# A change to a kernel

A Trainium2 kernel in Tile. Each change is traced through the code before it is run; then its result is given, and at the end why.

## The inputs

From the reference program:

~~~python
D_MODEL = 1024
BATCH = 1
SEQ = 256
DEPTH = 2
CHUNK = 64
D_POOL = D_MODEL // 4
POOL_WINDOWS = (2, 4, 8, 16)
N_POOL_GROUPS = len(POOL_WINDOWS)
POOL_GROUP = D_POOL // N_POOL_GROUPS
D_GMLP = 3 * D_MODEL // 8
GMLP_HEADS = 4
GMLP_HEAD_DIM = D_GMLP // GMLP_HEADS
GMLP_BLOCK = 128
D_CONV = D_MODEL - D_POOL - D_GMLP
CONV_WIDTH = 31
D_MIX = D_POOL + D_GMLP + D_CONV
D_IN = D_POOL + 2 * D_GMLP + 2 * D_CONV
D_FF = 2816
N_EXPERTS = 8
TOP_K = 2
D_FF_EXPERT = 3584
N_DENSE = (DEPTH + 1) // 2
N_MOE = DEPTH // 2
EPS = 1e-6
HEAD_DIM = 64
SWA_Q_HEADS = 8
SWA_KV_HEADS = 2
SWA_G = SWA_Q_HEADS // SWA_KV_HEADS
DSA_Q_HEADS = 8
DSA_KV_HEADS = 1
DSA_G = DSA_Q_HEADS // DSA_KV_HEADS
IDX_HEADS = 8
IDX_DIM = 32
TOPK_MAX = 256
WINDOW = 128
BLOCK = 128
ROPE_THETA = 10000.0
PLE_DIM = 256
MIX_WIDTH = (SWA_Q_HEADS + DSA_Q_HEADS) * HEAD_DIM
D_FF_2 = -(-(8 * D_MODEL) // (3 * 256)) * 256
DN_ALPHA = (2 * DEPTH) ** 0.25
DN_BETA = (8 * DEPTH) ** -0.25
LN_EPS = 1e-5
def setup_inputs(seed=0):
    out = dict(first_inputs(seed))
    for name, value in second_inputs(seed + 1).items():
        if name != "x":
            out[name + "_2"] = value
    return out
def setup_inputs(seed=0):
    import zlib
    import numpy as np
    out = dict(_drawn_inputs(seed))
    spreads = {}
    factors = {'attn_sinks_2': 8.0, 'idx_k_g_2': 8.0, 'idx_k_b_2': 8.0}
    for name, (base, spread) in spreads.items():
        noise = np.random.default_rng([zlib.crc32(name.encode()), seed]).standard_normal(out[name].shape)
        drawn = base * np.exp(spread * noise) if base else spread * noise
        out[name] = __import__('jax').numpy.asarray(drawn.astype(out[name].dtype))
    for name, factor in factors.items():
        out[name] = (out[name] * factor).astype(out[name].dtype)
    return out
~~~

## The kernel

This version passes the check below. Parts that the changes do not touch are left out, as marked.

~~~python
import numpy as np
from contextlib import ExitStack
import concourse.bass as bass
import concourse.tile as tile
from concourse import mybir
F32 = mybir.dt.float32
F32R = mybir.dt.float32r
BF16 = mybir.dt.bfloat16
I32 = mybir.dt.int32
AF = mybir.ActivationFunctionType
ALU = mybir.AluOpType
AX = mybir.AxisListType
T = 256
D = 1024
KD = 8
CH = 2048
NP = 12
FF = 2816
NFF = FF // 256
EXPERTS = 8
FE = 3584
NE = FE // 512
DEPTH = 2
WIN_OUT = (424, 512, 256, 512)
HEADS_A = (0, 4, 1, 5, 2, 6, 3, 7)
RMS_EPS = 1e-6
LN_EPS = 1e-5
ALPHA = float((2 * DEPTH) ** 0.25)
NEG = -1e30
# ... lines 30 to 32 left out
MAGIC = 12582912.0
def _ws(w, groups):
    k, n = w.shape
    t = w.reshape(k // 128, 128, n // 128, 128)
    return np.stack([
        np.concatenate([t[:, :, g, :].transpose(1, 0, 2) for g in grp], axis=2).reshape(128, -1)
        for grp in groups
    ])
def _ts(w, kt):
    k, n = w.shape
    return np.ascontiguousarray(
        w.reshape(k // (128 * kt), kt, 128, n).transpose(0, 2, 1, 3).reshape(-1, 128, kt * n))
def _cols(v):
    return v.reshape(-1, 128).T
def prep(i):
# ... lines 48 to 68 left out
    m["fd"] = _ts(a["ffn_wd"][0], 2)
    moe = np.empty((EXPERTS, NE, 6, 128, CH), np.float32)
    for s, nm in ((0, "moe_wg"), (2, "moe_wu")):
        w = a[nm][0].reshape(EXPERTS, 2, 4, 128, NE, 512)
        moe[:, :, s:s + 2] = w.transpose(0, 4, 1, 3, 2, 5).reshape(EXPERTS, NE, 2, 128, CH)
    w = a["moe_wd"][0].reshape(EXPERTS, NE, 2, 2, 128, D)
    moe[:, :, 4:6] = w.transpose(0, 1, 2, 4, 3, 5).reshape(EXPERTS, NE, 2, 128, CH)
    m["moe"] = moe.reshape(EXPERTS * NE * 6, 128, CH)
    m["router"] = np.ascontiguousarray(a["moe_router"][0].reshape(8, 128, 8).transpose(1, 0, 2).reshape(128, 64))
    cuts = np.cumsum([512, 128, 128, 512, 64, 64, 256, 32])
    for l in range(DEPTH):
# ... lines 80 to 90 left out
        m[f"gd{l}"] = _ts(a["w_down_2"][l], 2)
        pg = a["w_pg_2"][l]
        m[f"pg{l}"] = np.concatenate([_ts(pg[:, :512], 4), _ts(pg[:, 512:], 4)])
        m[f"pp{l}"] = _ts(a["w_pp_2"][l], 2)
        m[f"pT{l}"] = np.ascontiguousarray(a["p_2"][l, 0].reshape(256, 2, 128).transpose(2, 1, 0).reshape(128, 512))
    m["rows"] = np.concatenate(
        [a["norm1_g"][0], a["norm2_g"][0], a["norm1_g"][1], a["norm2_g"][1], a["final_g"],
         a["ln_in_g_2"], a["ln_in_b_2"]]
        + [a[n][l] for l in range(DEPTH) for n in ("ln1_g_2", "ln1_b_2", "ln2_g_2", "ln2_b_2")]
    ).reshape(15, D)
    m["small"] = np.concatenate(
        [a[n][l] for l in range(DEPTH) for n in ("gm_norm_g",)]
        + [a["attn_sinks_2"][l] for l in range(DEPTH)]
        + [a[n][l] for l in range(DEPTH) for n in ("idx_k_g_2", "idx_k_b_2")]).reshape(1, -1)
    m["pos"] = np.ascontiguousarray(a["positions_2"].reshape(2, 128).T)
    f = np.float32
    ident = np.eye(128, dtype=f)
# ... lines 108 to 121 left out
C_ID, C_CAUS, C_PREV, C_WIN, C_INV, C_IOTA, C_TRI = 0, 128, 256, 512, 544, 576, 832
ROW = {n: i for i, n in enumerate(
    ["n10", "n20", "n11", "n21", "final", "lnig", "lnib"]
    + [f"{n}{l}" for l in range(DEPTH) for n in ("ln1g", "ln1b", "ln2g", "ln2b")])}
class Net:
    def __init__(self, tc, I, out, ctx, stop=None):
        self.tc, self.nc, self.I, self.out, self.stop = tc, tc.nc, I, out, stop
        nc = self.nc
        P = lambda n, b, **k: ctx.enter_context(tc.tile_pool(name=n, bufs=b, **k))
        self.raws = P("raws", 4)
        self.whs = P("whs", 4)
        self.wls = P("wls", 4)
        self.cp = P("cp", 1)
        self.bcp = P("bcp", 2)
        self.st = P("st", 4)
        self.xs = P("xs", 2)
        self.act = P("act", 1)
        self.acc = P("acc", 4, space=bass.MemoryType.PSUM)
        self.wps = P("wps", 4, space=bass.MemoryType.PSUM)
        self.alt = 0
        cpt = lambda shape, dt, n: self.cp.tile(shape, dt, tag=n, name=n)
        self.x = cpt([128, 2, D], F32, "x")
        self.const = cpt([128, 960], F32, "const")
        self.ident = cpt([128, 128], F32, "ident")
        self.mhalf = cpt([128, 2], F32, "mhalf")
        self.small = cpt([128, 912], F32, "small")
        self.identr = cpt([128, 128], F32R, "identr")
        self.identb = cpt([128, 128], BF16, "identb")
        self.maskb = cpt([128, 256], BF16, "maskb")
        self.tri = cpt([128, 256], BF16, "tri")
        nc.vector.memset(self.mhalf, -0.5)
        self.after = ()
        for h in range(2):
            nc.sync.dma_start(self.x[:, 0, h * 512:h * 512 + 512], I["x"][0][:, h * 512:h * 512 + 512])
        self.first_row = self.row("n10")
        nc.sync.dma_start(self.ident, I["const"][:, C_ID:C_ID + 128])
        nc.sync.dma_start(self.x[:, 1], I["x"][1])
    def load_small(self):
        nc = self.nc
        nc.scalar.dma_start(self.const, self.I["const"])
        nc.vector.tensor_copy(self.identr, self.ident)
        nc.scalar.dma_start(self.small, self.I["small"].to_broadcast([128, 912]))
        nc.vector.tensor_copy(self.tri[:, :128], self.const[:, C_TRI:C_TRI + 128])
        nc.vector.memset(self.tri[:, 128:], 1.0)
        nc.vector.tensor_copy(self.identb, self.ident)
        nc.vector.tensor_copy(self.maskb, self.const[:, C_PREV:C_PREV + 256])
    def load(self, src):
        F = src.shape[-1]
        raw = self.raws.tile([128, CH], F32, tag="raw", name="raw")
        self.nc.sync.dma_start(raw[:, :F], src)
        return raw[:, :F]
    def split(self, raw):
        nc = self.nc
        F = raw.shape[-1]
        h = self.whs.tile([128, CH], F32R, tag="wh", name="wh")
        lo = self.wls.tile([128, CH], F32R, tag="wl", name="wl")
        with ExitStack() as e:
            for i in self.after:
                e.enter_context(self.tc.issue_after(i.ins))
            nc.scalar.activation(h[:, :F], raw, AF.Copy)
            nc.vector.tensor_tensor(lo[:, :F], raw, h[:, :F].bitcast(F32), op=ALU.subtract)
        return h[:, :F], lo[:, :F]
    def wchunk(self, src, cols):
        h, lo = self.split(self.load(src))
        v = lambda t: t.rearrange("p (k c) -> p k c", c=cols)
        return v(h), v(lo)
    def mm3(self, ps, a, b, start, stop):
        mm = self.nc.tensor.matmul
        mm(ps, a[0], b[0], start=start, stop=False)
        mm(ps, a[0], b[1], start=False, stop=False)
        mm(ps, a[1], b[0], start=False, stop=stop)
    def ws(self, ps, w, c0, xt, k0=0, first=True, last=True):
        n = w[0].shape[1]
        for k in range(n):
            self.mm3(ps, [t[:, k, c0:c0 + 128] for t in w], [t[:, k0 + k] for t in xt],
                     first and k == 0, last and k == n - 1)
    def tsm(self, ps, w, c0, n, xt, blk, k0, first, last, ks=None):
        kk = range(w[0].shape[1]) if ks is None else ks
        for j, k in enumerate(kk):
            self.mm3(ps, [t[:, k0 + k, blk * 128:blk * 128 + 128] for t in xt],
                     [t[:, k, c0:c0 + n] for t in w],
                     first and j == 0, last and j == len(kk) - 1)
    def pw(self):
        return self.wps.tile([128, 512], F32, tag="w", name="w")
    def pacc(self):
        return self.acc.tile([128, 512], F32, tag="acc", name="acc")
    def row(self, n):
        t = self.bcp.tile([128, D], F32, tag="row", name="row")
        i = ROW[n]
        self.nc.scalar.dma_start(t, self.I["rows"][i:i + 1, :].to_broadcast([128, D]))
        return t
    def hl(self, H, L, ps, scale=None, bias=None):
        nc = self.nc
        if scale is None and bias is None:
            i = nc.scalar.activation(H, ps, AF.Copy)
            j = nc.vector.tensor_tensor(L, ps, H.bitcast(F32), op=ALU.subtract)
        elif scale is not None:
            i = nc.scalar.activation(H, ps, AF.Copy, scale=scale)
            j = nc.vector.scalar_tensor_tensor(L, ps, scale, H.bitcast(F32), op0=ALU.mult, op1=ALU.subtract)
        else:
            i = nc.scalar.activation(H, ps, AF.Identity, bias=bias)
            j = nc.vector.scalar_tensor_tensor(L, ps, bias, H.bitcast(F32), op0=ALU.add, op1=ALU.subtract)
        return i, j
    def to_fm(self, src, xt, blk, kts):
        nc = self.nc
        for g in range(0, len(kts), 4):
            n = min(4, len(kts) - g)
            ps = self.pw()
            for j in range(n):
                nc.tensor.transpose(ps[:, j * 128:(j + 1) * 128], src[:, (g + j) * 128:(g + j + 1) * 128], self.ident)
            sl = (slice(None), slice(kts[g], kts[g] + n), slice(blk * 128, blk * 128 + 128))
            r = self.hl(xt[0][sl], xt[1][sl], ps[:, :n * 128].rearrange("p (k t) -> p k t", t=128))
        return r
    def new_xt(self):
        return (self.act.tile([128, KD, T], F32R, tag="xtH", name="xtH"),
                self.act.tile([128, KD, T], F32R, tag="xtL", name="xtL"))
    def rstd(self, var, eps):
        nc = self.nc
        v = self.st.tile([128, 1], F32, tag="ve", name="ve")
        nc.vector.tensor_scalar(v, var, eps, None, op0=ALU.add)
        r = self.st.tile([128, 1], F32, tag="rs", name="rs")
        nc.gpsimd.tensor_tensor(r, v, self.mhalf[:, :1], op=ALU.pow)
        return r
    def rms(self, src, g, out=None):
        nc = self.nc
        xs = self.xs.tile([128, D], F32, tag="xs", name="xs")
        ss = self.st.tile([128, 2], F32, tag="ss", name="ss")
        for h in range(2):
            s = slice(h * 512, h * 512 + 512)
            nc.scalar.activation(xs[:, s], src[:, s], AF.Square, scale=1.0 / 32.0, accum_out=ss[:, h:h + 1])
        ms = self.st.tile([128, 1], F32, tag="ms", name="ms")
        nc.vector.tensor_tensor(ms, ss[:, 0:1], ss[:, 1:2], op=ALU.add)
        r = self.rstd(ms, RMS_EPS)
        for h in range(2):
            s = slice(h * 512, h * 512 + 512)
            nc.vector.scalar_tensor_tensor((xs if out is None else out)[:, s], src[:, s], r, g[:, s], op0=ALU.mult, op1=ALU.mult)
        return xs
    def stats(self, src, n):
        nc = self.nc
        q = -(-n // 512)
        bs = self.st.tile([128, q, 6], F32, tag="bs", name="bs")
        for j in range(q):
            nc.vector.bn_stats(bs[:, j], src[:, j * 512:min(n, j * 512 + 512)])
        mv = self.st.tile([128, 2], F32, tag="mv", name="mv")
        nc.vector.bn_aggr(mv, bs)
        return mv
    def ln(self, src, g, b, out):
        nc = self.nc
        mv = self.stats(src, D)
        r = self.rstd(mv[:, 1:2], LN_EPS)
        t = self.xs.tile([128, D], F32, tag="xs", name="xs")
        for h in range(2):
            s = slice(h * 512, h * 512 + 512)
            nc.vector.scalar_tensor_tensor(t[:, s], src[:, s], mv[:, 0:1], g[:, s], op0=ALU.subtract, op1=ALU.mult)
            nc.vector.scalar_tensor_tensor(out[:, s], t[:, s], r, b[:, s], op0=ALU.mult, op1=ALU.add)
        return out
    def dump(self, name, ap):
        if self.stop == name:
            self.nc.sync.dma_start(self.out, ap)
            return True
        return False
    def mixers(self, l, xt, norm):
        nc, tc, I = self.nc, self.tc, self.I
        with tc.tile_pool(name=f"mx{l}", bufs=1) as mp, tc.tile_pool(name=f"mx2{l}", bufs=2) as mp2:
            cols = mp.tile([128, 111], F32, tag="cols", name="cols")
            gws = mp.tile([128, 4, 128], F32, tag="gws", name="gws")
            pwt = mp.tile([128, 2, 128], F32, tag="pwt", name="pwt")
            hc = mp.tile([128, 3, 286], F32, tag="hc", name="hc")
            ca = mp.tile([128, 3, 256], F32, tag="ca", name="ca")
            yt = (mp.tile([128, KD, T], F32R, tag="yH", name="yH"), mp.tile([128, KD, T], F32R, tag="yL", name="yL"))
            av = mp.tile([128, 2, 16 + T], F32, tag="av", name="av")
            u = mp.tile([128, 2, 384], F32, tag="u", name="u")
            vn = mp.tile([128, 2, 384], F32, tag="vn", name="vn")
            norm(0)
            nc.scalar.dma_start(cols, I[f"cols{l}"])
            dw = lambda c, k: cols[:, c * 31 + k:c * 31 + k + 1]
            col = lambda base, c: cols[:, base + c:base + c + 1]
            gm_g = self.small[:, 384 * l:384 * l + 384]
            wv = []
            def v_part(b):
                if not b:
                    wv[:] = [self.wchunk(I[f"wv{l}"][c], 384) for c in range(2)]
                ps = self.pw()
                for c in range(2):
                    self.tsm(ps[:, :384], wv[c], 0, 384, xt, b, 4 * c, c == 0, c == 1)
                sq = mp2.tile([128, 384], F32, tag="tmp", name="sq")
                ss = self.st.tile([128, 1], F32, tag="ms", name="ms")
                nc.scalar.activation(sq, ps[:, :384], AF.Square, scale=float(384 ** -0.5), accum_out=ss)
                r = self.rstd(ss, RMS_EPS)
                nc.vector.scalar_tensor_tensor(vn[:, b], ps[:, :384], r, gm_g, op0=ALU.mult, op1=ALU.mult)
# ... lines 312 to 322 left out
            def tap(c, k):
                if k == 30:
                    nc.vector.tensor_scalar(ca[:, c], hc[:, c, 30:286], dw(c, 30), col(93, c), op0=ALU.mult, op1=ALU.add)
                else:
                    nc.vector.scalar_tensor_tensor(ca[:, c], hc[:, c, k:k + 256], dw(c, k), ca[:, c], op0=ALU.mult, op1=ALU.add)
            def fill(n):
                for _ in range(n):
                    cs = [c for c in left if left[c]]
                    if not cs:
                        return
                    c = max(cs, key=lambda c: len(left[c]) - 3 * (c == fill.last))
                    fill.last = c
                    tap(c, left[c].pop(0))
            fill.last = None
            def pe_taps(c):
                ps = pst[c // 2][:, (c % 2) * 256:(c % 2) * 256 + 256]
                for k in range(NP):
                    d = mp2.tile([128, 128], F32, tag="dg", name="dg", bufs=4)
                    nc.scalar.activation(d, self.ident, AF.Copy, scale=dw(c, k))
                    nc.tensor.matmul(ps, d, hc[:, c, k:k + 256], start=k == 0, stop=k == NP - 1)
                nc.vector.tensor_tensor(ca[:, c], ca[:, c], ps, op=ALU.add)
            def glu(c, w):
                ps = self.pw()
                for j in range(2):
                    self.ws(ps[:, j * 256:j * 256 + 256], w, j * 128, xt)
                if c == 3:
                    nc.scalar.activation(av[:, :, 16:], ps.rearrange("p (j t) -> p j t", j=2), AF.Copy)
                    return
                th = mp2.tile([128, 512], F32, tag="tmp", name="th")
                nc.scalar.activation(th[:, :256], ps[:, :256], AF.Tanh, scale=0.5)
                nc.scalar.activation(th[:, 256:], ps[:, 256:], AF.Copy, scale=0.5)
                nc.vector.scalar_tensor_tensor(hc[:, c, 30:286], th[:, :256], 1.0, th[:, 256:], op0=ALU.add, op1=ALU.mult)
                left[c] = list(range(30, NP - 1, -1))
# ... lines 356 to 378 left out
            for b in range(2):
# ... lines 380 to 382 left out
                yb = mp2.tile([128, 384], F32, tag="tmp", name="yb")
# ... lines 384 to 390 left out
            py = mp.tile([128, 2, T], F32, tag="py", name="py")
            s2 = mp.tile([128, 2, 16 + T], F32, tag="s2", name="s2")
            s4 = mp.tile([128, 2, 16 + T], F32, tag="s4", name="s4")
            E = nc.gpsimd
# ... lines 395 to 398 left out
            s8 = mp.tile([128, 16 + T], F32, tag="s8", name="s8")
            E.memset(s8[:, 0:16], 0.0)
            E.tensor_tensor(s8[:, 16:], s4[:, 1, 16:], s4[:, 1, 12:12 + T], op=ALU.add)
            s16 = mp.tile([128, T], F32, tag="s16", name="s16")
# ... lines 403 to 416 left out
            sw = mp.tile([128, 3, T], F32, tag="sw", name="sw")
            st = (mp.tile([128, 3, T], F32R, tag="sH", name="sH"), mp.tile([128, 3, T], F32R, tag="sL", name="sL"))
            wpw = self.wchunk(I[f"wpw{l}"][0], 384)
            for b in range(2):
# ... lines 421 to 426 left out
                nt = mp2.tile([128, 384], F32, tag="tmp", name="nt")
# ... lines 428 to 435 left out
            def out_part(c, ks, first, last):
                for b in range(2):
                    for h in range(2):
                        self.tsm(acc[b][h], wo[c], h * 512, 512, yt, b, 2 * c, first, last, ks=ks)
# ... lines 440 to 455 left out
    def ffn(self, nm, xt, first_ts=False, after=()):
        nc, I = self.nc, self.I
        acc = [[self.pacc() for _ in range(2)] for _ in range(2)]
        pend = None
        def down(b, i, hd, wd):
            for h in range(2):
                self.tsm(acc[b][h], wd, h * 512, 512, hd, b, 0, i == 0, i == NFF - 1)
        for i in range(NFF):
            s = self.fh.tile([128, 512], F32, tag="fs", name="fs")
            hd = (self.fh.tile([128, 2, T], F32R, tag="fH", name="fH"), self.fh.tile([128, 2, T], F32R, tag="fL", name="fL"))
# ... lines 466 to 489 left out
            if i:
                self.after = ()
            if pend:
                down(0, *pend)
                if i < NFF - 1:
                    down(1, *pend)
            last, pend = pend, (i, hd, wd)
        down(0, *pend)
        down(1, *last)
        down(1, *pend)
        return acc
    def dense(self):
        nc, tc = self.nc, self.tc
        g = self.row("n20")
        xt = self.new_xt()
        for b in range(2):
            last = self.to_fm(self.rms(self.x[:, b], g), xt, b, list(range(8)))
        with tc.tile_pool(name="fh1", bufs=2) as self.fh:
            acc = self.ffn(("fg", "fu", "fd"), xt, True, last)
            for b in range(2):
                for h in range(2):
                    s = slice(h * 512, h * 512 + 512)
                    nc.vector.tensor_tensor(self.x[:, b, s], self.x[:, b, s], acc[b][h], op=ALU.add)
    def route(self, rp, g):
        nc, I = self.nc, self.I
        hT = (self.act.tile([128, 2, D], F32R, tag="xtH", name="hTH"), self.act.tile([128, 2, D], F32R, tag="xtL", name="hTL"))
        rt = rp.tile([128, 8, 8], F32, tag="rt", name="rt")
        nc.scalar.dma_start(rt, I["router"].rearrange("p (k e) -> p k e", k=8))
        gate = rp.tile([128, 2, 8], F32, tag="gate", name="gate")
        mask = rp.tile([128, 2, 8], BF16, tag="mask", name="mask")
        pos = rp.tile([128, 2, 8], F32, tag="pos", name="pos")
        m2 = rp.tile([128, 2, 8], F32, tag="m2", name="m2")
        nc.vector.memset(m2, 3e38)
        for b in range(2):
            h = self.rms(self.x[:, b], g)
            xT = self.xg.tile([128, 8, 128], F32, tag="xg", name="xTf")
            for q in range(2):
                ps = self.pw()
                for j in range(4):
                    nc.tensor.transpose(ps[:, j * 128:j * 128 + 128], h[:, (4 * q + j) * 128:(4 * q + j) * 128 + 128], self.ident)
                o = xT[:, 4 * q:4 * q + 4].rearrange("p k t -> p (k t)")
                if q:
                    nc.vector.tensor_copy(o, ps)
                else:
                    nc.scalar.activation(o, ps, AF.Copy)
            ps = self.pw()
            for k in range(8):
                nc.tensor.matmul(ps[0:8, 0:128], rt[:, k], xT[:, k], start=k == 0, stop=k == 7)
            lT = rp.tile([8, 128], F32, tag="lT", name="lT")
            nc.vector.tensor_copy(lT, ps[0:8, 0:128])
            nc.tensor.transpose(ps[:, 128:136], lT, self.ident[0:8, 0:8])
            lg = rp.tile([128, 8], F32, tag="lg", name="lg")
            nc.vector.tensor_copy(lg, ps[:, 128:136])
            nc.scalar.activation(hT[0][:, b], h, AF.Copy)
            m8 = rp.tile([128, 8], F32, tag="m8", name="m8")
            nc.vector.max(m8, lg)
            nc.vector.tensor_copy(m2[:, b, 0:2], m8[:, 0:2])
            rest = rp.tile([128, 8], F32, tag="rest", name="rest")
            nc.vector.match_replace(rest, m2[:, b], lg, -3e38)
            mk = rp.tile([128, 8], F32, tag="mk", name="mk")
            nc.vector.tensor_tensor(mk, rest, lg, op=ALU.not_equal)
            nc.vector.tensor_copy(mask[:, b], mk)
            ps2 = self.pw()
            for j in range(b):
                nc.tensor.matmul(ps2[:, 0:8], self.tri[:, 128:256], mask[:, j], start=j == 0, stop=False)
            nc.tensor.matmul(ps2[:, 0:8], self.tri[:, 0:128], mask[:, b], start=b == 0, stop=True)
            nc.vector.tensor_scalar(pos[:, b], mk, -1e4, 1e4, op0=ALU.mult, op1=ALU.add)
            nc.vector.tensor_tensor(pos[:, b], pos[:, b], ps2[:, 0:8], op=ALU.add)
            nc.vector.tensor_tensor(hT[1][:, b], h, hT[0][:, b].bitcast(F32), op=ALU.subtract)
            nm = rp.tile([128, 1], F32, tag="nm", name="nm")
            nc.vector.tensor_scalar(nm, m8[:, 0:1], -1.0, None, op0=ALU.mult)
            nc.scalar.activation(lg, lg, AF.Exp, bias=nm)
            nc.vector.tensor_tensor(lg, lg, mk, op=ALU.mult)
            sm = rp.tile([128, 1], F32, tag="sm", name="sm")
            nc.vector.tensor_reduce(sm, lg, axis=AX.X, op=ALU.add)
            nc.vector.reciprocal(sm, sm)
            nc.vector.tensor_scalar(gate[:, b], lg, sm, None, op0=ALU.mult)
        ps = self.pw()
        for b in range(2):
            nc.tensor.matmul(ps[:, 0:8], self.tri[:, 128:256], mask[:, b], start=b == 0, stop=b == 1)
        cnt = rp.tile([1, 2], F32, tag="cnt", name="cnt")
        nc.vector.tensor_reduce(cnt[:, 0:1], ps[0:1, 0:8], axis=AX.X, op=ALU.max)
        cnti = rp.tile([1, 1], I32, tag="cnti", name="cnti")
        nc.vector.tensor_copy(cnti, cnt[:, 0:1])
        return hT, gate, pos, cnti
    def one_hot(self, pos, es, base):
        nc = self.nc
        n = len(es)
        S = self.sp.tile([128, 2, n, 128], F32R, tag="S", name="S")
        iota = self.const[:, C_IOTA + base:C_IOTA + base + 128]
        for b in range(2):
            for j, e in enumerate(es):
                nc.vector.tensor_scalar(S[:, b, j], iota, pos[:, b, e], None, op0=ALU.is_equal)
        ST = []
        for j in range(n):
            ps = self.wps.tile([128, 2, 128], F32R, tag="w", name="sT")
            for b in range(2):
                nc.tensor.transpose(ps[:, b], S[:, b, j], self.identr)
            t = self.sp.tile([128, 2, 128], F32R, tag="ST", name="ST", bufs=4)
            nc.scalar.activation(t, ps.bitcast(F32), AF.Copy)
            ST.append(t)
        return S, ST
    def gather(self, hT, S):
        nc = self.nc
        n = S.shape[2] * 128
        xg = self.xg.tile([128, 2, 8, n], F32R, tag="xg", name="xg")
        for k in range(8):
            ps = self.pw()
            for i in range(2):
                for b in range(2):
                    nc.tensor.matmul(ps[:, i * n:i * n + n], hT[i][:, b, k * 128:k * 128 + 128],
                                     S[:, b].rearrange("p j s -> p (j s)"), start=b == 0, stop=b == 1)
            o = xg[:, :, k, :]
            v = ps[:, :2 * n].rearrange("p (i s) -> p i s", i=2)
            if k % 4 == 3:
                nc.vector.tensor_copy(o, v)
            else:
                nc.scalar.activation(o, v, AF.Copy)
        return xg
    def expert(self, src, xg, j, ST, gate):
        nc = self.nc
        xt = [xg[:, i] for i in range(2)]
        sl = slice(j * 128, j * 128 + 128)
        acc = [self.pacc() for _ in range(2)]
        def up(i, s):
            ps = self.pw()
            for c in range(2):
                w = self.wchunk(src(i * 6 + s + c), 512)
                for k in range(4):
                    self.mm3(ps, [t[:, 4 * c + k, sl] for t in xt], [t[:, k] for t in w],
                             c == 0 and k == 0, c == 1 and k == 3)
            return ps
        def turn(sg):
            ps = self.pw()
            for m in range(4):
                nc.tensor.transpose(ps[:, m * 128:m * 128 + 128], sg[:, m * 128:m * 128 + 128], self.ident)
            hd = [self.fh.tile([128, 4, 128], F32R, tag=t, name=t) for t in ("fH", "fL")]
            self.hl(hd[0], hd[1], ps.rearrange("p (m t) -> p m t", m=4))
            return hd
        def down(i, hd):
            for c in range(2):
                wd = self.wchunk(src(i * 6 + 4 + c), D)
                for h in range(2):
                    for k in range(2):
                        self.mm3(acc[h], [t[:, 2 * c + k] for t in hd], [t[:, k, h * 512:h * 512 + 512] for t in wd],
                                 i == 0 and c == 0 and k == 0, i == NE - 1 and c == 1 and k == 1)
        sg = None
        for i in range(NE):
            pg = up(i, 0)
            sn = self.fh.tile([128, 512], F32, tag="fs", name="fs")
            nc.scalar.activation(sn, pg, AF.Silu)
            hd = turn(sg) if i else None
            pu = up(i, 2)
            nc.vector.tensor_tensor(sn, pu, sn, op=ALU.mult)
            if i:
                down(i - 1, hd)
            sg = sn
        down(NE - 1, turn(sg))
        y = [self.xs.tile([128, D], F32R, tag="xs", name=t) for t in ("yH", "yL")]
        for h in range(2):
            s = slice(h * 512, h * 512 + 512)
            self.hl(y[0][:, s], y[1][:, s], acc[h])
        for b in range(2):
            for h in range(2):
                s = slice(h * 512, h * 512 + 512)
                ps = self.pw()
                for i in range(2):
                    nc.tensor.matmul(ps, ST[:, b], y[i][:, s], start=i == 0, stop=i == 1)
                nc.vector.scalar_tensor_tensor(self.x[:, b, s], ps, gate(b), self.x[:, b, s], op0=ALU.mult, op1=ALU.add)
    def moe(self):
        nc, tc, I = self.nc, self.tc, self.I
        g, fin = self.row("n21"), self.row("final")
        with tc.tile_pool(name="rp", bufs=1) as rp, tc.tile_pool(name="xg", bufs=2) as self.xg, \
                tc.tile_pool(name="sp", bufs=2) as self.sp, tc.tile_pool(name="fh2", bufs=2) as self.fh:
            hT, gate, pos, cnti = self.route(rp, g)
            nxt = None
            for p in range(EXPERTS // 2):
                es = [slice(2 * p, 2 * p + 1), slice(2 * p + 1, 2 * p + 2)]
                if nxt is None:
                    S, ST = self.one_hot(pos, es, 0)
                    nxt = (self.gather(hT, S), ST)
                xg, ST = nxt
                for j in range(2):
                    e = 2 * p + j
                    if j == 1 and p < EXPERTS // 2 - 1:
                        S, ST2 = self.one_hot(pos, [slice(e + 1, e + 2), slice(e + 2, e + 3)], 0)
                        nxt = (self.gather(hT, S), ST2)
                    elif j == 1:
                        lnio = self.xg.tile([128, 2, D], F32, tag="xg", name="lnio")
                        for i, n in enumerate(("lnig", "lnib")):
                            nc.scalar.dma_start(lnio[:, i], I["rows"][ROW[n]:ROW[n] + 1, :].to_broadcast([128, D]))
                    self.expert(lambda c, e=e: I["moe"][e * NE * 6 + c], xg, j, ST[j], lambda b, e=e: gate[:, b, e:e + 1])
            most = nc.values_load(cnti[0:1, 0:1], min_val=0, max_val=T)
            with tc.If(most > 128):
                with tc.For_i(0, EXPERTS, 1) as e:
                    S, ST = self.one_hot(pos, [bass.ds(e, 1)], 128)
                    xg = self.gather(hT, S)
                    self.expert(lambda c: I["moe"][bass.ds(e * (NE * 6) + c, 1)].rearrange("o p c -> p (o c)"),
                                xg, 0, ST[0], lambda b: gate[:, b, bass.ds(e, 1)])
            if self.done("moe"):
                return
            self.w_h1 = [self.wchunk(I["h10"][c], 424) for c in range(2)]
            self.middle(fin, lnio[:, 0], lnio[:, 1])
    def middle(self, fin, g, o):
        for b in range(2):
            self.rms(self.x[:, b], fin, self.x[:, b])
            self.ln(self.x[:, b], g, o, self.x[:, b])
    def rope_tables(self):
        nc = self.nc
        pos = self.cp.tile([128, 2], I32, tag="pos", name="pos")
        nc.scalar.dma_start(pos, self.I["pos"])
        pf = self.st.tile([128, 2], F32, tag="pf", name="pf")
        nc.vector.tensor_copy(pf, pos)
        self.cos = self.cp.tile([128, 2, 32], F32, tag="cos", name="cos")
        self.sin = self.cp.tile([128, 2, 32], F32, tag="sin", name="sin")
        half_pi = self.st.tile([128, 1], F32, tag="hp", name="hp")
        nc.vector.memset(half_pi, float(np.pi / 2))
        t = lambda n: self.st.tile([128, 2, 32], F32, tag=n, name=n, bufs=1)
# ... lines 708 to 711 left out
        nc.vector.tensor_scalar(k, k, -MAGIC, None, op0=ALU.add)
        src = ang
        for c in (TWO_PI_1, TWO_PI_2, TWO_PI_3):
            nc.vector.scalar_tensor_tensor(r, k, -c, src, op0=ALU.mult, op1=ALU.add)
            src = r
        nc.vector.tensor_scalar(r, r, 3.1415925, -3.1415925, op0=ALU.min, op1=ALU.max)
        nc.scalar.activation(self.sin, r, AF.Sin)
        nc.vector.scalar_tensor_tensor(r, r, -1.0, r, op0=ALU.mult, op1=ALU.max)
        nc.scalar.activation(self.cos, r, AF.Sin, scale=-1.0, bias=half_pi)
    def rope(self, out, src, n, d, b):
        nc = self.nc
        h = d // 2
        st = 32 // h
        v = lambda t: t.rearrange("p (n s h) -> p n s h", n=n, s=2)
        cs = self.cos[:, b, ::st].unsqueeze(1)
        sn = self.sin[:, b, ::st].unsqueeze(1).to_broadcast([128, n, h])
        t = self.ap.tile([128, 512], F32, tag="rl", name="rt")[:, :n * d]
        s4, o4, t4 = v(src), v(out), v(t)
        for i in range(2):
            nc.vector.tensor_tensor(o4[:, :, i], s4[:, :, i], cs.to_broadcast([128, n, h]), op=ALU.mult)
            nc.vector.tensor_tensor(t4[:, :, i], s4[:, :, 1 - i], sn, op=ALU.mult)
        nc.vector.tensor_tensor(o4[:, :, 0], o4[:, :, 0], t4[:, :, 0], op=ALU.subtract)
        nc.vector.tensor_tensor(o4[:, :, 1], o4[:, :, 1], t4[:, :, 1], op=ALU.add)
    def turn(self, out, src, n, b):
        nc = self.nc
        ps = self.pw()
        for j in range(n):
            nc.tensor.transpose(ps[:, j * 128:j * 128 + 128], src[:, j * 128:j * 128 + 128], self.ident)
        nc.scalar.activation(out[:, :, b * 128:b * 128 + 128], ps[:, :n * 128].rearrange("p (n t) -> p n t", n=n), AF.Copy)
    def scores(self, qT, kT, b, M, sinks):
# ... lines 742 to 744 left out
        S = self.ap.tile([128, 8, 256], F32, tag="S", name="S")
        st = lambda n: self.st.tile([128, 8], F32, tag=n, name=n)
        mx, sm, nm, rc = st("mx"), st("sm"), st("nm"), st("rc")
        banks = []
        for g in range(0, 4, nh):
            ps = [self.pacc() for _ in range(2)]
            for hf in range(2):
                nc.tensor.matmul(ps[hf], self.identb, M.unsqueeze(1).to_broadcast([128, nh, nk]), start=True, stop=False)
            for j in range(nh):
                for hf in range(2):
                    r = slice(64 * hf, 64 * hf + 64)
                    nc.tensor.matmul(ps[hf][:, j * nk:j * nk + nk], qT[r, g + j, b * 128:b * 128 + 128], kT[r, 0, 0:nk],
                                     start=False, stop=j == nh - 1)
            for hf in range(2):
# ... lines 759 to 761 left out
                banks.append((h0, v))
        if sinks is not None:
            nc.vector.scalar_tensor_tensor(mx, mx, 0.125, sinks, op0=ALU.mult, op1=ALU.max)
            nc.vector.tensor_scalar(nm, mx, -1.0, None, op0=ALU.mult)
        else:
            nc.vector.tensor_scalar(nm, mx, -0.125, None, op0=ALU.mult)
        for h0, v in banks:
            for j in range(nh):
                h = h0 + j
                nc.scalar.activation(S[:, h, :nk], v[:, j], AF.Exp, bias=nm[:, h:h + 1], scale=0.125, accum_out=sm[:, h:h + 1])
        if sinks is not None:
            es = st("es")
            nc.vector.tensor_tensor(es, sinks, nm, op=ALU.add)
            nc.scalar.activation(es, es, AF.Exp)
            nc.vector.tensor_tensor(sm, sm, es, op=ALU.add)
        nc.vector.reciprocal(rc, sm)
        return S, rc
    def values(self, kind, S, rc, v, b, mix):
        nc = self.nc
        nk = 128 * (b + 1)
        po = self.pw()
        for hf in range(2):
            for j in range(4):
                h = 4 * hf + j
                nc.vector.tensor_scalar(S[:, h, :nk], S[:, h, :nk], rc[:, h:h + 1], None, op0=ALU.mult)
            pT = self.ap.tile([128, 2, 512], F32, tag="pT", name="pT")
            for t in range(b + 1):
                ps = self.pw()
                for j in range(4):
                    nc.tensor.transpose(ps[:, j * 128:j * 128 + 128], S[:, 4 * hf + j, t * 128:t * 128 + 128], self.ident)
                if t:
                    nc.vector.tensor_copy(pT[:, t], ps)
                else:
                    nc.scalar.activation(pT[:, t], ps, AF.Copy)
            for t in range(b + 1):
                nc.tensor.matmul(po[64 * hf:64 * hf + 64, :], v[hf][:, t], pT[:, t], start=t == 0, stop=t == b)
        sl = (slice(None), slice(4 * kind, 4 * kind + 4), slice(b * 128, b * 128 + 128))
        self.hl(mix[0][sl], mix[1][sl], po.rearrange("p (j t) -> p j t", j=4))
    def proj(self, nm, widths, xt, ws=None):
        ws = ws or [self.wchunk(self.I[nm][c], widths) for c in range(self.I[nm].shape[0])]
        kt = 8 // len(ws)
        ps = [self.pw() for _ in range(2)]
        for b in range(2):
            for c, w in enumerate(ws):
                self.tsm(ps[b][:, :widths], w, 0, widths, xt, b, c * kt, c == 0, c == len(ws) - 1)
        return ps
    def select(self, qT, kT, wi, b, idx):
# ... lines 809 to 818 left out
        for q in range(4):
            rl = ap.tile([128, 512], F32, tag="rl", name="rl")
# ... lines 821 to 829 left out
        w = ap.tile([128, 256], F32, tag="wk", name="wk", bufs=1)[:, :nk]
        cur = a
        for _ in range(8):
            m8 = self.st.tile([128, 8], F32, tag="m8", name="m8")
# ... lines 834 to 837 left out
        m = ap.tile([128, 256], BF16, tag="md", name="md")[:, :nk]
# ... lines 839 to 842 left out
    def gate_part(self, l, base):
        nc = self.nc
        pT = self.ap.tile([128, 512], F32, tag="rl", name="pTr")
        nc.scalar.dma_start(pT, self.I[f"pT{l}"])
        pt = [self.ap.tile([128, 2, T], F32R, tag="ro", name=t) for t in ("pH", "pL")]
        self.hl(pt[0], pt[1], pT.rearrange("p (k t) -> p k t", k=2))
        w = self.wchunk(self.I[f"pp{l}"][0], D)
        for b in range(2):
            for h in range(2):
                ps = self.pw()
                self.tsm(ps, w, h * 512, 512, pt, b, 0, True, True)
                nc.scalar.activation(base[:, b, h * 512:h * 512 + 512], ps, AF.Copy, scale=0.5)
    def attention(self, l, xt, base):
        nc = self.nc
        ap = self.ap
        one = lambda shape, n: ap.tile(shape, F32, tag=n, name=n, bufs=1)
# ... lines 859 to 863 left out
        ro = lambda n: ap.tile([128, 512], F32, tag="ro", name=n)
        ps = self.proj(f"h1{l}", 424, xt, self.w_h1)
        self.gate_part(l, base)
        self.after = ()
        for b in range(2):
# ... lines 869 to 872 left out
            kn = self.st.tile([128, 32], F32, tag="kn", name="kn", bufs=2)
# ... lines 874 to 887 left out
        ps = self.proj(f"h3{l}", 256, xt)
# ... lines 889 to 893 left out
        ps = self.proj(f"h4{l}", 512, xt)
# ... lines 895 to 902 left out
        ps = self.proj(f"h2{l}", 512, xt)
# ... lines 904 to 912 left out
        acc = [[self.pacc() for _ in range(2)] for _ in range(2)]
# ... lines 914 to 926 left out
    def add_norm(self, src, scale, acc, g, o, out):
        nc = self.nc
        pre = self.xs.tile([128, D], F32, tag="xs", name="pre")
        bs = self.st.tile([128, 2, 6], F32, tag="bs", name="bs")
# ... lines 931 to 937 left out
        mv = self.st.tile([128, 2], F32, tag="mv", name="mv")
# ... lines 939 to 944 left out
    def hybrid(self, l, xt):
        nc, tc, I = self.nc, self.tc, self.I
        with tc.tile_pool(name=f"pl{l}", bufs=1) as pl:
            base = pl.tile([128, 2, D], F32, tag="base", name="base")
            g, o = self.row(f"ln1g{l}"), self.row(f"ln1b{l}")
            with tc.tile_pool(name=f"ap{l}", bufs=2) as self.ap:
# ... lines 951 to 956 left out
            with tc.tile_pool(name=f"fh{l + 3}", bufs=2) as self.fh:
                for h in range(2):
                    s = slice(h * 512, h * 512 + 512)
                    ws = w0 if h == 0 else [self.wchunk(I[f"pg{l}"][2 * h + c], 512) for c in range(2)]
                    for b in range(2):
# ... lines 962 to 964 left out
                        th = self.fh.tile([128, 512], F32, tag="fs", name="th")
# ... lines 966 to 977 left out
    def block2(self):
        self.rope_tables()
        for l in range(DEPTH):
            xt = self.new_xt()
            for b in range(2):
                self.after = self.to_fm(self.x[:, b], xt, b, list(range(8)))
            self.hybrid(l, xt)
            if self.done(f"hyb{l}"):
                return
    def done(self, name):
        if self.stop != name:
            return False
        for b in range(2):
            self.nc.sync.dma_start(self.out[b * 128:b * 128 + 128, :], self.x[:, b])
        return True
# ... lines 993 to 996 left out
            def norm(b):
                self.last = self.to_fm(self.rms(self.x[:, b], g), xt, b, list(range(8)))
                if l == 0 and b == 0:
                    self.load_small()
# ... lines 1001 to 1012 left out
def build(tc, I, out, stop=None):
    with ExitStack() as ctx:
        n = Net(tc, I, out, ctx, stop)
        if n.block1():
            return
        n.block2()
OUTS = [((1, T, D), "float32")]
def kernel(**inputs):
    import concourse.bacc as bacc
    from concourse.bass_utils import run_bass_kernel_spmd
    nc = bacc.Bacc("TRN2", target_bir_lowering=False, num_devices=1)
    arrays = prep(inputs)
    I = {n: nc.dram_tensor(n, a.shape, mybir.dt.from_np(a.dtype), kind="ExternalInput").ap() for n, a in arrays.items()}
    out = nc.dram_tensor("out", (T, D), F32, kind="ExternalOutput").ap()
    with tile.TileContext(nc) as tc:
        build(tc, I, out)
    r = run_bass_kernel_spmd(nc, [arrays], core_ids=[0])
    return r.results[0]["out"].reshape(1, T, D)
~~~

## The check

Each version is built for the chip and then run in the instruction-level simulator with its race detector on. The run must end, and the outputs must be finite and agree with the reference within bounds. A version can fail by a data race, a semaphore race, a deadlock, NaN or inf, wrong values, a read of memory that it has not written, or a refusal by the build. The simulator fills memory that was never written with NaN and refuses most reads of bytes that still belong to an earlier tile. Tile gives a tile its slot at its first write; tiles of one tag take their slots in the order in which the code first writes them, while other ready work may be reordered; a deadlock over slots is found when the kernel is built. The race detector takes semaphore waits and drains, with what follows from them, as order. Queue order serves between TensorE's matmuls and transposes, except in the row-tile case below; on another engine it does not order a compute instruction's write after an earlier compute instruction's read, whatever the distance. It also counts as data races, when nothing orders them, two engines on one PSUM bank and 32-partition quadrant, reads included; two matmuls from different row tiles of one tiling mode into one bank and quadrant; and two Pool instructions in which different Q7 cores both read or both write the same 16 partitions, the cores being counted from each operand's start partition. A wait on an engine's compute instruction covers its earlier compute instructions. Most reads of SBUF or PSUM bytes last written under another tensor's name are refused, padding included.

## Change 1, to the kernel above

~~~diff
--- before.py
+++ after.py
@@ -606,17 +606,16 @@
             else:
                 nc.scalar.activation(o, v, AF.Copy)
         return xg
-    def expert(self, src, xg, j, ST, gate):
-        nc = self.nc
-        xt = [xg[:, i] for i in range(2)]
-        sl = slice(j * 128, j * 128 + 128)
-        acc = [self.pacc() for _ in range(2)]
-        def up(i, s):
+    def experts(self, jobs):
+        nc = self.nc
+        pend = None
+        def up(job, i, s):
+            src, xg, j, _, _ = job
             ps = self.pw()
             for c in range(2):
                 w = self.wchunk(src(i * 6 + s + c), 512)
                 for k in range(4):
-                    self.mm3(ps, [t[:, 4 * c + k, sl] for t in xt], [t[:, k] for t in w],
+                    self.mm3(ps, [xg[:, q, 4 * c + k, j * 128:j * 128 + 128] for q in range(2)], [t[:, k] for t in w],
                              c == 0 and k == 0, c == 1 and k == 3)
             return ps
         def turn(sg):
@@ -626,69 +625,72 @@
             hd = [self.fh.tile([128, 4, 128], F32R, tag=t, name=t) for t in ("fH", "fL")]
             self.hl(hd[0], hd[1], ps.rearrange("p (m t) -> p m t", m=4))
             return hd
-        def down(i, hd):
+        def down(job, i, acc, hd):
             for c in range(2):
-                wd = self.wchunk(src(i * 6 + 4 + c), D)
+                wd = self.wchunk(job[0](i * 6 + 4 + c), D)
                 for h in range(2):
                     for k in range(2):
                         self.mm3(acc[h], [t[:, 2 * c + k] for t in hd], [t[:, k, h * 512:h * 512 + 512] for t in wd],
                                  i == 0 and c == 0 and k == 0, i == NE - 1 and c == 1 and k == 1)
-        sg = None
-        for i in range(NE):
-            pg = up(i, 0)
-            sn = self.fh.tile([128, 512], F32, tag="fs", name="fs")
-            nc.scalar.activation(sn, pg, AF.Silu)
-            hd = turn(sg) if i else None
-            pu = up(i, 2)
-            nc.vector.tensor_tensor(sn, pu, sn, op=ALU.mult)
-            if i:
-                down(i - 1, hd)
-            sg = sn
-        down(NE - 1, turn(sg))
-        y = [self.xs.tile([128, D], F32R, tag="xs", name=t) for t in ("yH", "yL")]
-        for h in range(2):
-            s = slice(h * 512, h * 512 + 512)
-            self.hl(y[0][:, s], y[1][:, s], acc[h])
-        for b in range(2):
+            if i < NE - 1:
+                return
+            y = [self.xs.tile([128, D], F32R, tag="xs", name=t) for t in ("yH", "yL")]
             for h in range(2):
                 s = slice(h * 512, h * 512 + 512)
-                ps = self.pw()
-                for i in range(2):
-                    nc.tensor.matmul(ps, ST[:, b], y[i][:, s], start=i == 0, stop=i == 1)
-                nc.vector.scalar_tensor_tensor(self.x[:, b, s], ps, gate(b), self.x[:, b, s], op0=ALU.mult, op1=ALU.add)
+                self.hl(y[0][:, s], y[1][:, s], acc[h])
+            _, _, _, ST, gate = job
+            for b in range(2):
+                for h in range(2):
+                    s = slice(h * 512, h * 512 + 512)
+                    ps = self.pw()
+                    for q in range(2):
+                        nc.tensor.matmul(ps, ST[:, b], y[q][:, s], start=q == 0, stop=q == 1)
+                    nc.vector.scalar_tensor_tensor(self.x[:, b, s], ps, gate(b), self.x[:, b, s], op0=ALU.mult, op1=ALU.add)
+        for job in jobs:
+            acc = [self.pacc() for _ in range(2)]
+            for i in range(NE):
+                pg = up(job, i, 0)
+                sn = self.fh.tile([128, 512], F32, tag="fs", name="fs")
+                nc.scalar.activation(sn, pg, AF.Silu)
+                hd = turn(pend[3]) if pend else None
+                pu = up(job, i, 2)
+                nc.vector.tensor_tensor(sn, pu, sn, op=ALU.mult)
+                if pend:
+                    down(*pend[:3], hd)
+                pend = (job, i, acc, sn)
+        down(*pend[:3], turn(pend[3]))
     def moe(self):
         nc, tc, I = self.nc, self.tc, self.I
         g, fin = self.row("n21"), self.row("final")
         with tc.tile_pool(name="rp", bufs=1) as rp, tc.tile_pool(name="xg", bufs=2) as self.xg, \
                 tc.tile_pool(name="sp", bufs=2) as self.sp, tc.tile_pool(name="fh2", bufs=2) as self.fh:
             hT, gate, pos, cnti = self.route(rp, g)
-            nxt = None
-            for p in range(EXPERTS // 2):
-                es = [slice(2 * p, 2 * p + 1), slice(2 * p + 1, 2 * p + 2)]
-                if nxt is None:
-                    S, ST = self.one_hot(pos, es, 0)
-                    nxt = (self.gather(hT, S), ST)
-                xg, ST = nxt
-                for j in range(2):
-                    e = 2 * p + j
-                    if j == 1 and p < EXPERTS // 2 - 1:
-                        S, ST2 = self.one_hot(pos, [slice(e + 1, e + 2), slice(e + 2, e + 3)], 0)
-                        nxt = (self.gather(hT, S), ST2)
-                    elif j == 1:
-                        lnio = self.xg.tile([128, 2, D], F32, tag="xg", name="lnio")
-                        for i, n in enumerate(("lnig", "lnib")):
-                            nc.scalar.dma_start(lnio[:, i], I["rows"][ROW[n]:ROW[n] + 1, :].to_broadcast([128, D]))
-                    self.expert(lambda c, e=e: I["moe"][e * NE * 6 + c], xg, j, ST[j], lambda b, e=e: gate[:, b, e:e + 1])
+            def pair(p):
+                S, ST = self.one_hot(pos, [slice(2 * p + j, 2 * p + j + 1) for j in range(2)], 0)
+                return self.gather(hT, S), ST
+            def jobs():
+                nxt = pair(0)
+                for e in range(EXPERTS):
+                    p, j = divmod(e, 2)
+                    if j == 0:
+                        xg, ST = nxt
+                    elif p < EXPERTS // 2 - 1:
+                        nxt = pair(p + 1)
+                    yield (lambda c, e=e: I["moe"][e * NE * 6 + c]), xg, j, ST[j], (lambda b, e=e: gate[:, b, e:e + 1])
+            self.experts(jobs())
+            lnio = self.xg.tile([128, 2, D], F32, tag="xg", name="lnio")
+            for i, n in enumerate(("lnig", "lnib")):
+                nc.scalar.dma_start(lnio[:, i], I["rows"][ROW[n]:ROW[n] + 1, :].to_broadcast([128, D]))
+            self.w_h1 = [self.wchunk(I["h10"][c], 424) for c in range(2)]
             most = nc.values_load(cnti[0:1, 0:1], min_val=0, max_val=T)
             with tc.If(most > 128):
                 with tc.For_i(0, EXPERTS, 1) as e:
                     S, ST = self.one_hot(pos, [bass.ds(e, 1)], 128)
                     xg = self.gather(hT, S)
-                    self.expert(lambda c: I["moe"][bass.ds(e * (NE * 6) + c, 1)].rearrange("o p c -> p (o c)"),
-                                xg, 0, ST[0], lambda b: gate[:, b, bass.ds(e, 1)])
+                    self.experts([(lambda c: I["moe"][bass.ds(e * (NE * 6) + c, 1)].rearrange("o p c -> p (o c)"),
+                                   xg, 0, ST[0], lambda b: gate[:, b, bass.ds(e, 1)])])
             if self.done("moe"):
                 return
-            self.w_h1 = [self.wchunk(I["h10"][c], 424) for c in range(2)]
             self.middle(fin, lnio[:, 0], lnio[:, 1])
     def middle(self, fin, g, o):
         for b in range(2):
~~~

### Trace

1. The hunks in order:
   - `expert` becomes `experts(jobs)`. `up` now takes a job tuple and slices `xg[:, q, 4 * c + k, j * 128:j * 128 + 128]`. It touches tags `w`, `raw`, `wh`, `wl`.
   - `down` takes `(job, i, acc, hd)`. At `i == NE - 1` it also does the copy-out to `xs` and the scatter into `self.x`. It touches `acc`, `xs`, `w`, `ST`.
   - The driver keeps `pend = (job, i, acc, sn)` across jobs, with tags `fs`, `fH`, `fL`.
   - In `moe`, `pair` and the generator `jobs` replace the nested loops (tags `S`, `ST`, `xg`). `lnio` moves behind the static experts.
   - `self.w_h1` moves in front of the `tc.If`, and the loop calls `experts([...])`. This touches `wh` and `wl`.

2. Are the operands of `up` the same? Before, `xt = [xg[:, i] for i in range(2)]` was indexed `t[:, 4 * c + k, sl]`. Now the same index is applied directly. For a pair, xg is [128, 2, 8, 256], and j = 1 takes columns 128 to 255. In the loop n = 128 and j = 0 takes 0 to 127. Every index is in bounds, and the list order (high, low) is kept. `start` and `stop` still run over c = 0, k = 0 to c = 1, k = 3.

3. Python scoping. `src, xg, j, _, _ = job` unpacks five values, and the generator and the loop both yield five. `down(*pend[:3], hd)` passes job, i, acc, hd in the declared order. Inside `down` the scatter loop uses `q`, so `i` keeps its value. The static lambdas bind `e=e`. The loop lambdas use the current loop `e` inside the body that traces them. This closes.

4. Trips of the driver.
   - Job 0, i = 0: `pend` is None, so there are `up(0)`, Silu, `up(2)`, the multiply, and then pend = (job0, 0, acc0, sn).
   - Job 0, i = 1: `turn` reads sn0, and `down(job0, 0, acc0)` starts the accumulation with `i == 0 and c == 0 and k == 0`.
   - Job 1, i = 0: pend = (job0, 6, acc0, sn6). `turn(sn6)` and then `down(job0, 6, acc0)` with stop at i = 6, then the copy-out and scatter for expert 0.
   - Job 1, i = 1: the first write of acc1.
   - End: `down(*pend[:3], turn(pend[3]))` closes job 7.

   Each expert gets i = 0..6 exactly once, with its own weights, ST and gate.

5. Can two accumulation groups meet in one bank? Each `pacc()` is [128, 512] fp32, which is 2048 bytes, one whole bank, and the tag has four slots. acc1 is first written after acc0's last matmul, and acc2 takes a slot once acc0 or an older tile is free. Two halves per job make at most four tiles. Within a bank, the group's first matmul has start and covers 128 partitions. The Trainium skill's PSUM page says a `first_mm` clears only the bank it writes, so distinct banks do not disturb one another. Closed.

6. Slots of `fs`, `fH`, `fL`, two each. At job 1, i = 0, sn0 of job 1 is written while job 0's sn6 is live. That is two. The next sn is written after `turn` has read sn6. hd has one pair live at a time. The pattern equals the interior trips. `w` has four slots: pg is read by Silu before the transposes in `turn`. The `ps` of `turn` is read by `hl`, and pu is read by the multiply. Only then come the scatter tiles. Nothing waits on a later-emitted reader.

7. Does the prefetched pair block on a slot held by the delayed `down`? At e = 1 the generator runs `pair(1)` while job 0's last `down` is still to be emitted.
   - ST has four slots: ST00 and ST01 are live, and two new ones make four.
   - At e = 3 `pair(2)` needs the slots of ST00 and ST01. ST01 was last read in job 1's final `down`, emitted in job 2, i = 0, before e = 3.
   - xg has two slots. `pair(2)` takes pair 0's slot, whose last reader was `up` of job 1, i = 6.
   - S has two slots and is consumed inside `pair`.

   At e = 7, p = 3 and no pair is made. Closed.

8. `xs` has two slots, taken by yH and yL at each job end. The next job's yH waits for the previous scatter matmuls, emitted seven trips earlier. `hl` writes both 512-column halves before the scatter reads them. The scatter updates `self.x` in place, expert after expert, in the same order as before. Closed.

9. `lnio` is now written after all static work. The `xg` sequence is two xTf, four pair tiles, lnio, and the loop's xg. lnio takes the slot of pair 2, and the loop's xg takes pair 3's. Pair 3's last reader is `up` of job 7, before the If. lnio is [128, 2, 1024] fp32, 8 KiB, smaller than a pair's 16 KiB. Both rows are fully written by the two DMAs before `middle` reads them. Closed.

10. The new access with the longest life is `self.w_h1`. Two chunks sit in two of four `wh` and two of four `wl` slots over the whole `For_i`, and their readers (`self.proj(f"h1{l}", 424, xt, self.w_h1)`) come after it. Does the loop body then starve? It is traced once and makes 7 × 6 = 42 chunks. Each chunk's matmuls follow its own `wchunk` at once: in `up` the k loop, in `down` the h and k loops. So one live chunk suffices for progress and two slots remain. `raw` is released by `split`, before the If.

11. Would the 42 chunks instead need the slots of w_h1 in strict rotation? The third chunk of the body would then wait for a reader behind the loop, which would be a deadlock at build. The allocator is described as taking slots from a free pool, with a release depending on all accessors of each tile. Under that rule the third chunk reuses a slot freed by the first. The printed lines do not show rotation, so the suspicion closes on the free-pool rule, with some doubt remaining.

12. Are the w_h1 bytes intact and ordered after the loop? They are written by ScalarE and VectorE before the If, their slots stay owned, and no body tile may take them. The loop's semaphore resets are surrounded by drain and all-engine barriers. lnio already lived across the same If in the passing version. On the untaken branch nothing writes them. The width is 424 and each chunk has 4 k-tiles, so `F` is 1696, within 2048. The two chunks cover all eight k-tiles.

13. The moved `wchunk` uses `self.after`. The printed lines of `moe` do not set it, so likely no extra edge is added. The attention lines are partly left out, but the printed `proj` call takes `w_h1` unchanged. An early return at `done("moe")` does not occur with stop None.

14. Weighing: there is no changed arithmetic, no new engine or operand form, and no shared bank. The riskiest new access is w_h1 held across the loop. It is closed by `self.whs = P("whs", 4)` leaving two slots for chunks consumed one at a time. The alternative would be a slot deadlock at build under strict rotation. The forecast is that the version passes.

Verdict before the run: it passes the check (chance of passing: 77 in 100).

### Result

The version deadlocked.

~~~text
DeadlockException: Deadlock detected!
Tile row_12143 (needed by I-12144, InstDMACopy from kernel.py::211) is waiting for a slot of tag 'row' (without tag= or offset=, a tile's tag is its name) of pool 'bcp' (bufs=2); all of that tag's slots are held by row_12141, row_3619.
Tile wh_11156 (needed by I-11081, BassTileConditionalBlock from kernel.py::686) is waiting for a slot of tag 'wh' (without tag= or offset=, a tile's tag is its name) of pool 'whs' (bufs=4); only 2 of that tag's slots are held (by wh_11057, wh_11063), but this control-flow block can't start until as many are free as its body uses.
If the tiles on a line above must be live at the same time, raise bufs= for their tag or give some of them another tag.
  line 1029, in kernel: with tile.TileContext(nc) as tc:
~~~

## Trying a fix

The `wh` line of the message names the fault: the conditional block cannot start until as many `wh` slots are free as its body uses. The loop body makes 7 × 6 = 42 chunks, so it cycles through all four slots; step 10 counted only one live chunk. The line `self.w_h1 = ...`, moved before `tc.If`, holds two, evidently wh_11057 and wh_11063, whose reader `proj` follows the block. Two free slots never become four. `wl` has the same shortage. The `row` line is a consequence: row_3619 is likely `fin`, read by `middle` behind the block. One repair is to leave four `wh` and four `wl` slots free at the block. Only that line returns behind the `If`; `experts` stays.

~~~diff
--- before.py
+++ after.py
@@ -682,5 +682,4 @@
             for i, n in enumerate(("lnig", "lnib")):
                 nc.scalar.dma_start(lnio[:, i], I["rows"][ROW[n]:ROW[n] + 1, :].to_broadcast([128, D]))
-            self.w_h1 = [self.wchunk(I["h10"][c], 424) for c in range(2)]
             most = nc.values_load(cnti[0:1, 0:1], min_val=0, max_val=T)
             with tc.If(most > 128):
@@ -692,4 +691,5 @@
             if self.done("moe"):
                 return
+            self.w_h1 = [self.wchunk(I["h10"][c], 424) for c in range(2)]
             self.middle(fin, lnio[:, 0], lnio[:, 1])
     def middle(self, fin, g, o):
~~~

No `wh` or `wl` tile then lives across the block, so its body can have all four slots of each; `fin` is released after it and frees the `row` slot. `lnio` still holds one of two `xg` slots, but the body needs one, as in the passing version. No memory is added. The remaining risk is a fault in the cross-expert pipeline that the deadlock hid; its accumulators and prefetched pairs fit by count, so a pass is likely. Chance of passing: 90 in 100.

The patched version passed the check.

The run confirms that the fault is gone and that the merged `experts` passes; the patched version was not run on a chip. It does not show that the body needs all four `wh` slots, only that two were too few, and the `wl` shortage was never reported. The patch cures the fault. It gives up preparing `w_h1` ahead of the block; the cross-expert order and the later `lnio` stay.

## Why change 1 failed

The rule stands in the message: a control-flow block does not start until as many slots of a tag are free as its body uses. A tile written before the block cannot free its slot in time when its reader behind the block depends on the block. In the passing kernel `w_h1` was made after the block, so no `wh` or `wl` tile lived across it.

On a chip. The build stops while the instructions are being ordered, so no program exists and nothing reaches a chip.

The trace in hindsight. Step 10 went wrong: "So one live chunk suffices for progress and two slots remain." It judged the body chunk by chunk, and took it as enough that the chunks can follow one another through two slots. The count of 42 chunks was right, but it was never turned into a number of slots that must be free at block entry.

Step 11 asked about a build deadlock over the same slots, then tested only strict rotation and closed on the free-pool rule. That rule was not the deciding one: the comparison belongs at block entry, between the slots that `P("whs", 4)` still has free and the slots that the body uses.

Step 12 asked only whether the bytes survive, and there `lnio` crossing the same block is fair support. It says nothing about the slots of `wh`: `lnio` held one of two `xg` slots, and the body makes a single `xg`. Step 14 repeated the error with "leaving two slots for chunks consumed one at a time". Surviving a block and leaving it enough slots are different questions.

To carry over. When a tile is written before a control-flow block such as `tc.If` and its reader after the block depends on the block, it still holds its slot at block entry. Where the body, as here, uses no tile of its tag made before the block, count for that tag the slots then left free and compare them with the slots that the body uses, since the block cannot start on fewer. Slots are not tiles: the patched version passed with 42 chunks in the body and four `wh` slots.
